# Expert-loop schedule: new order and placement of the hidden transposes, token transposes and scatter products between weight units, with new tile splits `DT` and `HR`

A Trainium2 kernel in raw Bass, reviewed for correctness before it was run.

## The reference

~~~python
import math
import jax, jax.numpy as jnp
from jax import lax
import numpy as np
D_MODEL = 1024
BATCH = 1
SEQ = 256
DEPTH = 1
DEC_BATCH = 1
DEC_SEQ = 512
PAST_LEN = 128
DIFF_HEADS = 4
DIFF_HEAD_DIM = 64
DIFF_WIDTH = DIFF_HEADS * 2 * DIFF_HEAD_DIM
NA_HEADS = 8
NA_HEAD_DIM = 64
NA_WIDTH = NA_HEADS * NA_HEAD_DIM
GRID_W = 64
NA_WIN_ROWS = 8
NA_WIN_COLS = 16
NA_QCB = NA_WIN_COLS
NA_KCB = 2 * NA_WIN_COLS
NA_NCB = GRID_W // NA_QCB
GATE_WIDTH = 2 * D_MODEL
IN_SPLITS = [DIFF_WIDTH, 2 * DIFF_WIDTH, 3 * DIFF_WIDTH, 3 * DIFF_WIDTH + NA_WIDTH, 3 * DIFF_WIDTH + 2 * NA_WIDTH, 3 * DIFF_WIDTH + 3 * NA_WIDTH]
IN_WIDTH = 3 * DIFF_WIDTH + 3 * NA_WIDTH + GATE_WIDTH
T5_BUCKETS = 32
T5_MAX_DIST = 128
Q_BLOCK = 128
N_EXPERTS = 16
EXPERT_FF = 2816
CAPACITY_FACTOR = 2
EPS = 1e-6
kernel_name = "hybrid_diffattn_natten_ec_encoder"
def rms_norm(x, g):
    x32 = x.astype(jnp.float32)
    y = x32 * lax.rsqrt(jnp.mean(x32 * x32, axis=-1, keepdims=True) + EPS)
    return (y * g.astype(jnp.float32)).astype(x.dtype)
def t5_bucket(rel):
    nb = T5_BUCKETS // 2
    max_exact = nb // 2
    side = jnp.where(rel > 0, nb, 0)
    n = jnp.abs(rel)
    nf = jnp.maximum(n, 1).astype(jnp.float32)
    large = max_exact + (jnp.log(nf / max_exact) / math.log(T5_MAX_DIST / max_exact) * (nb - max_exact)).astype(jnp.int32)
    large = jnp.minimum(large, nb - 1)
    return side + jnp.where(n < max_exact, n, large)
def diff_attention(q1, q2, k1, k2, v, lam, rel_bias):
    B, H, S, hd = q1.shape
    nb = S // Q_BLOCK
    kpos = jnp.arange(S, dtype=jnp.int32)
    table = rel_bias.astype(jnp.float32)
    def to_blocks(q):
        return jnp.moveaxis(q.reshape(B, H, nb, Q_BLOCK, hd), 2, 0)
    def block(args):
        qa, qb, i = args
        qpos = i * Q_BLOCK + jnp.arange(Q_BLOCK, dtype=jnp.int32)
        bias = jnp.transpose(table[t5_bucket(kpos[None, :] - qpos[:, None])], (2, 0, 1))
        p1 = jax.nn.softmax(jnp.einsum('bhqd,bhkd->bhqk', qa, k1).astype(jnp.float32) + bias, axis=-1)
        p2 = jax.nn.softmax(jnp.einsum('bhqd,bhkd->bhqk', qb, k2).astype(jnp.float32) + bias, axis=-1)
        a = (p1 - lam * p2).astype(v.dtype)
        return jnp.einsum('bhqk,bhke->bhqe', a, v)
    out = lax.map(block, (to_blocks(q1), to_blocks(q2), jnp.arange(nb, dtype=jnp.int32)))
    return jnp.moveaxis(out, 0, 2).reshape(B, H, S, v.shape[-1])
def na_column_structure():
    c = np.arange(GRID_W)
    col_start = np.clip(c - NA_WIN_COLS // 2, 0, GRID_W - NA_WIN_COLS).reshape(NA_NCB, NA_QCB)
    kblk_start = np.clip(np.arange(NA_NCB) * NA_QCB - NA_WIN_COLS // 2, 0, GRID_W - NA_KCB)
    kcol_idx = kblk_start[:, None] + np.arange(NA_KCB)[None, :]
    kc = kcol_idx[:, None, :]
    cs = col_start[:, :, None]
    col_valid = (kc >= cs) & (kc < cs + NA_WIN_COLS)
    dc = kc - c.reshape(NA_NCB, NA_QCB)[:, :, None]
    dc_idx = np.clip(dc + NA_WIN_COLS - 1, 0, 2 * NA_WIN_COLS - 2)
    return kcol_idx, col_valid, dc_idx
def neighborhood_attention(q, k, v, rpb):
    B, S, H, hd = q.shape
    rows = S // GRID_W
    wr = min(NA_WIN_ROWS, rows)
    kcol_idx, col_valid, dc_idx = na_column_structure()
    kg = k.reshape(B, rows, GRID_W, H, hd)
    vg = v.reshape(B, rows, GRID_W, H, hd)
    qg = jnp.moveaxis(q.reshape(B, rows, GRID_W, H, hd), 1, 0)
    table = rpb.astype(jnp.float32)
    mask = col_valid[:, :, None, :]
    def row_fn(args):
        q_row, r = args
        rs = jnp.clip(r - wr // 2, 0, rows - wr)
        k_blk = lax.dynamic_slice_in_dim(kg, rs, wr, axis=1)[:, :, kcol_idx]
        v_blk = lax.dynamic_slice_in_dim(vg, rs, wr, axis=1)[:, :, kcol_idx]
        qb = q_row.reshape(B, NA_NCB, NA_QCB, H, hd)
        logits = jnp.einsum('bjqhd,bwjkhd->bhjqwk', qb, k_blk).astype(jnp.float32)
        dr_idx = rs + jnp.arange(wr, dtype=jnp.int32) - r + (NA_WIN_ROWS - 1)
        bias = jnp.transpose(table[:, dr_idx][:, :, dc_idx], (0, 2, 3, 1, 4))
        logits = jnp.where(mask, logits + bias, -jnp.inf)
        p = jax.nn.softmax(logits, axis=(-2, -1)).astype(v.dtype)
        out = jnp.einsum('bhjqwk,bwjkhd->bjqhd', p, v_blk)
        return out.reshape(B, GRID_W, H, hd)
    out = lax.map(row_fn, (qg, jnp.arange(rows, dtype=jnp.int32)))
    return jnp.moveaxis(out, 0, 1).reshape(B, S, H, hd)
def token_mixer(x, lambda_init, norm_g, w_in, diff_qn, diff_kn, lq1, lk1, lq2, lk2, diff_subln, rel_bias,
                na_qn, na_kn, na_rpb, w_br_diff, w_br_na, w_out):
    B, S, _ = x.shape
    h = rms_norm(x, norm_g)
    proj = h @ w_in
    dq, dk, dv, nq, nk, nv, gates = jnp.split(proj, IN_SPLITS, axis=-1)
    dq = rms_norm(dq.reshape(B, S, DIFF_HEADS, 2, DIFF_HEAD_DIM), diff_qn) * (DIFF_HEAD_DIM ** -0.5)
    dk = rms_norm(dk.reshape(B, S, DIFF_HEADS, 2, DIFF_HEAD_DIM), diff_kn)
    q1 = jnp.transpose(dq[..., 0, :], (0, 2, 1, 3))
    q2 = jnp.transpose(dq[..., 1, :], (0, 2, 1, 3))
    k1 = jnp.transpose(dk[..., 0, :], (0, 2, 1, 3))
    k2 = jnp.transpose(dk[..., 1, :], (0, 2, 1, 3))
    dv = jnp.transpose(dv.reshape(B, S, DIFF_HEADS, 2 * DIFF_HEAD_DIM), (0, 2, 1, 3))
    f32 = jnp.float32
    lam = (jnp.exp(jnp.sum(lq1.astype(f32) * lk1.astype(f32))) - jnp.exp(jnp.sum(lq2.astype(f32) * lk2.astype(f32)))
           + lambda_init)
    o = diff_attention(q1, q2, k1, k2, dv, lam, rel_bias)
    o = rms_norm(o, diff_subln) * (1.0 - lambda_init)
    y_diff = jnp.transpose(o, (0, 2, 1, 3)).reshape(B, S, DIFF_WIDTH)
    nq = rms_norm(nq.reshape(B, S, NA_HEADS, NA_HEAD_DIM), na_qn) * (NA_HEAD_DIM ** -0.5)
    nk = rms_norm(nk.reshape(B, S, NA_HEADS, NA_HEAD_DIM), na_kn)
    nv = nv.reshape(B, S, NA_HEADS, NA_HEAD_DIM)
    y_na = neighborhood_attention(nq, nk, nv, na_rpb).reshape(B, S, NA_WIDTH)
    g_diff, g_na = jnp.split(jax.nn.sigmoid(gates), 2, axis=-1)
    merged = g_diff * (y_diff @ w_br_diff) + g_na * (y_na @ w_br_na)
    return x + merged @ w_out
def expert_choice_ffn(h, w_router, w_gate, w_up, w_down):
    B, S, D = h.shape
    n = B * S
    cap = CAPACITY_FACTOR * n // N_EXPERTS
    t = h.reshape(n, D)
    aff = jax.nn.softmax((t @ w_router).astype(jnp.float32), axis=-1)
    gate, idx = lax.top_k(aff.T, cap)
    def expert(args):
        wg, wu, wd, ix, g = args
        xe = t[ix]
        he = jax.nn.silu(xe @ wg) * (xe @ wu)
        return (he @ wd) * g[:, None].astype(he.dtype)
    ye = lax.map(expert, (w_gate, w_up, w_down, idx, gate))
    y = jnp.zeros((n, D), h.dtype).at[idx.reshape(-1)].add(ye.reshape(-1, D))
    return y.reshape(B, S, D)
def setup_inputs(seed: int = 0) -> dict:
    key = jax.random.key(seed)
    ks = jax.random.split(key, 24)
    f32 = jnp.float32
    def nrm(k, shape, scale):
        return scale * jax.random.normal(k, shape, f32)
    def gain(k, shape):
        return 1.0 + 0.02 * jax.random.normal(k, shape, f32)
    return {
        "x_prompt": nrm(ks[0], (BATCH, SEQ, D_MODEL), 1.0),
        "x_sample": nrm(ks[1], (DEC_BATCH, DEC_SEQ, D_MODEL), 1.0),
        "norm1_g": gain(ks[2], (DEPTH, D_MODEL)),
        "w_in": nrm(ks[3], (DEPTH, D_MODEL, IN_WIDTH), D_MODEL ** -0.5),
        "diff_q_norm": gain(ks[4], (DEPTH, DIFF_HEAD_DIM)),
        "diff_k_norm": gain(ks[5], (DEPTH, DIFF_HEAD_DIM)),
        "lambda_q1": nrm(ks[6], (DEPTH, DIFF_HEAD_DIM), 0.1),
        "lambda_k1": nrm(ks[7], (DEPTH, DIFF_HEAD_DIM), 0.1),
        "lambda_q2": nrm(ks[8], (DEPTH, DIFF_HEAD_DIM), 0.1),
        "lambda_k2": nrm(ks[9], (DEPTH, DIFF_HEAD_DIM), 0.1),
        "diff_subln_g": gain(ks[10], (DEPTH, 2 * DIFF_HEAD_DIM)),
        "rel_bias": nrm(ks[11], (T5_BUCKETS, DIFF_HEADS), 0.2),
        "na_q_norm": gain(ks[12], (DEPTH, NA_HEAD_DIM)),
        "na_k_norm": gain(ks[13], (DEPTH, NA_HEAD_DIM)),
        "na_rpb": nrm(ks[14], (DEPTH, NA_HEADS, 2 * NA_WIN_ROWS - 1, 2 * NA_WIN_COLS - 1), 0.2),
        "w_branch_diff": nrm(ks[15], (DEPTH, DIFF_WIDTH, D_MODEL), DIFF_WIDTH ** -0.5),
        "w_branch_na": nrm(ks[16], (DEPTH, NA_WIDTH, D_MODEL), NA_WIDTH ** -0.5),
        "w_out": nrm(ks[17], (DEPTH, D_MODEL, D_MODEL), D_MODEL ** -0.5),
        "norm2_g": gain(ks[18], (DEPTH, D_MODEL)),
        "w_router": nrm(ks[19], (DEPTH, D_MODEL, N_EXPERTS), D_MODEL ** -0.5),
        "w_expert_gate": nrm(ks[20], (DEPTH, N_EXPERTS, D_MODEL, EXPERT_FF), D_MODEL ** -0.5),
        "w_expert_up": nrm(ks[21], (DEPTH, N_EXPERTS, D_MODEL, EXPERT_FF), D_MODEL ** -0.5),
        "w_expert_down": nrm(ks[22], (DEPTH, N_EXPERTS, EXPERT_FF, D_MODEL), EXPERT_FF ** -0.5),
    }
def reference(x_prompt, x_sample, norm1_g, w_in, diff_q_norm, diff_k_norm, lambda_q1, lambda_k1, lambda_q2,
              lambda_k2, diff_subln_g, rel_bias, na_q_norm, na_k_norm, na_rpb, w_branch_diff, w_branch_na,
              w_out, norm2_g, w_router, w_expert_gate, w_expert_up, w_expert_down):
    def run(x):
        for l in range(DEPTH):
            lambda_init = 0.8 - 0.6 * math.exp(-0.3 * l)
            x = token_mixer(x, lambda_init, norm1_g[l], w_in[l], diff_q_norm[l], diff_k_norm[l],
                            lambda_q1[l], lambda_k1[l], lambda_q2[l], lambda_k2[l], diff_subln_g[l], rel_bias,
                            na_q_norm[l], na_k_norm[l], na_rpb[l], w_branch_diff[l], w_branch_na[l], w_out[l])
            x = x + expert_choice_ffn(rms_norm(x, norm2_g[l]), w_router[l], w_expert_gate[l],
                                      w_expert_up[l], w_expert_down[l])
        return x
    y_prompt = run(x_prompt)
    y_sample = run(x_sample)
    return (y_prompt, y_sample)
_drawn_inputs = setup_inputs
def setup_inputs(seed=0):
    import zlib
    import numpy as np
    out = dict(_drawn_inputs(seed))
    spreads = {}
    factors = {'norm1_g': 2.838,
     'diff_q_norm': 4.521,
     'diff_k_norm': 3.909,
     'lambda_q1': 3.732,
     'lambda_k2': 8.0,
     'diff_subln_g': 4.205,
     'na_q_norm': 8.0,
     'na_k_norm': 8.0,
     'na_rpb': 2.69,
     'norm2_g': 3.677}
    for name, (base, spread) in spreads.items():
        noise = np.random.default_rng([zlib.crc32(name.encode()), seed]).standard_normal(out[name].shape)
        drawn = base * np.exp(spread * noise) if base else spread * noise
        out[name] = __import__('jax').numpy.asarray(drawn.astype(out[name].dtype))
    for name, factor in factors.items():
        out[name] = (out[name] * factor).astype(out[name].dtype)
    return out
~~~

## The kernel before

This version passed the check below.

Parts that the change does not touch are left out, as marked.

~~~python
import math
from contextlib import ExitStack
import concourse.bass as bass
from concourse import mybir
P = 128
D = 1024
SP_, SS = 256, 512
N = SP_ + SS
NT = N // P
KD = D // P
HW = 512
FF = 2816
E = 16
HF = FF // 2
QF = FF // 4
QC = QF // 2
FT = HF // P
CP, CS = 2 * SP_ // E, 2 * SS // E
CAP = CP + CS
EPS = 1e-6
LAM0 = 0.8 - 0.6 * math.exp(0.0)
BW = 896
NA_ROWS = 15
GROUPS = [(0, 2), (2, 4)]
F32 = mybir.dt.float32
F32R = mybir.dt.float32r
I32 = mybir.dt.int32
ALU = mybir.AluOpType
ACT = mybir.ActivationFunctionType
AX = mybir.AxisListType
C_ID, C_MASK, C_TOK, C_SLOT, C_POW = 0, 128, 192, 198, 262
C_W = C_POW + 64
UNIT = 4 * 512
CHUNKS = []
for _stage, _kinds in (("pd", ("q", "k", "v")), ("pn", ("q", "k", "v")),
                       ("g", ("gate_d0", "br_d0", "gate_d1", "br_d1", "gate_n0", "br_n0", "gate_n1", "br_n1")),
                       ("o", ("out0", "out1"))):
    for _kind in _kinds:
        _at = CHUNKS[-1][2] + CHUNKS[-1][3] if CHUNKS else 0
        CHUNKS.append((_stage, _kind, _at, 1 if _kind[:2] == "br" else 2))
UNITS = CHUNKS[-1][2] + CHUNKS[-1][3]
XU = []
for _q in range(4):
    XU += [("gate", _q, 0), ("gate", _q, 1)]
    if _q == 2:
        XU += [("down", 0, _c) for _c in range(4)]
    XU += [("up", _q, 0), ("up", _q, 1)]
XU += [("down", 1, _c) for _c in range(4)]
NXU = len(XU)
XUNIT = 3 * D
DT = [(0, 3), (3, 3), (6, 3), (9, 2)]
HR = [(0, 4), (4, 4), (8, FT - 8)]
RAWS, SPLITS = 4, 3
def after(kind, part, c=1):
    return XU.index((kind, part, c))
MISC = {after("gate", 1): [("hidden", 0)],
        after("gate", 2): [("hidden", 1), ("hidden", 2)],
        after("down", 0, 3): [("scatter", _j) for _j in range(6)],
        after("gate", 3): [("hidden", 3)],
        after("up", 3): [("tokens", 0), ("tokens", 1)] + [("scatter", _j) for _j in range(6, 12)]
        + [("hidden", 4), ("hidden", 5)]}
USES = [(w, m) for w in sorted(MISC) for m in MISC[w]]
NU = len(USES)
PRE = 2
NH_ = sum(m[0] != "scatter" for _, m in USES)
def use_no(kind, i):
    return [m for _, m in USES].index((kind, i))
def encoder(nc, x_prompt, x_sample, norm1_g, w_in, diff_q_norm, diff_k_norm, lambda_q1, lambda_k1, lambda_q2,
            lambda_k2, diff_subln_g, rel_bias, na_q_norm, na_k_norm, na_rpb, w_branch_diff, w_branch_na, w_out,
            norm2_g, w_router, w_expert_gate, w_expert_up, w_expert_down, consts, t5_onehot, y_prompt, y_sample):
    ctx = ExitStack()
    with ctx:
        BASE = -(-nc.sbuf_base // 64) * 64
        def at(name, off, cols, parts=P, dt=F32):
            return nc.alloc_sbuf_tensor_at(name, [parts, cols], dt, offset=BASE + 4 * off)[:, :]
        def sem(name):
            return ctx.enter_context(nc.semaphore(name))
        cst = at("cst", 0, C_W)
        small = at("small", 328, 400)
        wrt_v = at("wrt", 728, KD * E).rearrange("p (k e) -> p k e", k=KD)
        idxf = at("idxf", 856, E + 1, CAP)
        gate_s = at("gate_s", 880, E + 1, CAP)
        idxi = at("idxi", 904, E + 1, CAP, I32)
        cur_f = at("cur_f", 928, 1, CAP)
        cur_g = at("cur_g", 936, 1, CAP)
        xv = at("x", 960, NT * D).rearrange("p (t d) -> p t d", t=NT)
        y_tok = {"diff": at("yd", 960, NT * HW).rearrange("p (t n) -> p t n", t=NT),
                 "na": at("yn", 960 + 3072, NT * HW).rearrange("p (t n) -> p t n", t=NT)}
        hTh = at("hT_high", 7104, 6144, dt=F32R).rearrange("p (k n) -> p k n", k=KD)
        hTl = at("hT_low", 13248, 6144, dt=F32R).rearrange("p (k n) -> p k n", k=KD)
        wraw = at("w_raw", 19392, 2 * UNIT).rearrange("p (b k n) -> p b k n", b=2, k=4)
        wh = at("w_high", 23488, 2 * UNIT, dt=F32R).rearrange("p (b k n) -> p b k n", b=2, k=4)
        wl = at("w_low", 27584, 2 * UNIT, dt=F32R).rearrange("p (b k n) -> p b k n", b=2, k=4)
        qT = at("qT", 31680, 3072).rearrange("p (c n) -> p c n", c=4)
        kT = at("kT", 34752, 3072).rearrange("p (c n) -> p c n", c=4)
        vv = at("v", 37824, 3072).rearrange("p (t n) -> p t n", t=NT)
        sT = at("s", 40896, 4096).rearrange("p (b m n) -> p b m n", b=4, m=2)
        sq = at("sq", 40896, 1024).rearrange("p (b n) -> p b n", b=2)
        qn = at("qn", 41920, 1024).rearrange("p (b n) -> p b n", b=2)
        bias = at("bias", 44992, 2 * BW).rearrange("p (b n) -> p b n", b=2)
        aT = at("aT", 46784, 1024).rearrange("p (b n) -> p b n", b=2)
        hn = at("hn", 31680, 2048).rearrange("p (b n) -> p b n", b=2)
        junk = at("junk", 33728, 1024)
        g1b = at("g1b", 37824, 1024)
        napad = at("napad", 47808, 128, 120)
        t5h = at("t5h", 47936, 1024, 32)
        t5b = at("t5b", 48960, 1024, 4)
        t5t = at("t5t", 49984, 4, 32)
        lamv = at("lamv", 50048, 256).rearrange("p (v d) -> p v d", v=4)
        yTh = at("yT_high", 31680, 3072, dt=F32R).rearrange("p (c n) -> p c n", c=4)
        yTl = at("yT_low", 34752, 3072, dt=F32R).rearrange("p (c n) -> p c n", c=4)
        mm_ = at("merged", 37824, NT * D).rearrange("p (t n) -> p t n", t=NT)
        sg_n = at("sig_na", 43968, NT * HW).rearrange("p (t n) -> p t n", t=NT)
        tn = at("tn", 7104, 2048).rearrange("p (b n) -> p b n", b=2)
        tT = at("tT", 9152, 2048).rearrange("p (b k n) -> p b k n", b=2, k=KD)
        g2b = at("g2b", 11200, 1024)
        G = at("G", 12224, 2048).rearrange("p (b e s) -> p b e s", b=2, e=E)
        rk = at("rk", 14272, 96).rearrange("p (t e) -> p t e", t=NT)
        R = at("R", 14368, 192).rearrange("p (t e c) -> p t e c", t=NT, c=2)
        junk2 = at("junk2", 19392, 1024)
        affT = at("affT", 48704, 768, E)
        work = at("work", 49472, 768, E)
        selT = at("selT", 50240, 768, E)
        cumT = at("cumT", 51008, 768, E)
        ones = at("ones", 51776, 512, E)
        xl = at("x_w_low", 7104, SPLITS * XUNIT, dt=F32R).rearrange("p (b n) -> p b n", b=SPLITS)
        xh = at("x_w_high", 16320, SPLITS * XUNIT, dt=F32R).rearrange("p (b n) -> p b n", b=SPLITS)
        xTh = at("xT_high", 25536, KD * CAP, dt=F32R)
        xTl = at("xT_low", 26304, KD * CAP, dt=F32R)
        hidh = at("hidden_high", 27072, FT * CAP, dt=F32R)
        hidl = at("hidden_low", 28128, FT * CAP, dt=F32R)
        yeh = at("y_high", 29184, D, CAP, dt=F32R)
        yel = at("y_low", 30208, D, CAP, dt=F32R)
        xraw = at("x_w_raw", 31680, RAWS * XUNIT).rearrange("p (b n) -> p b n", b=RAWS)
        scat = at("scatter_onehot", 43968, N, CAP, dt=F32R)
        xe = at("gathered", 44736, D, CAP)
        hid = at("hidden", 45760, HF, CAP)
        sg = at("silu", 47168, QF, CAP)
        iota_tok = at("iota_tok", 47872, N, CAP)
        ident = cst[:, C_ID:C_ID + 128]
        mask = cst[:, C_MASK:C_MASK + 64]
        tokid = cst[:, C_TOK:C_TOK + NT]
        slot1 = cst[:, C_SLOT:C_SLOT + 64]
        mhalf = cst[:, C_POW:C_POW + 64]
        ss = small[:, 0:32].rearrange("p (b n) -> p b n", b=4)
        rs = small[:, 32:64].rearrange("p (b n) -> p b n", b=4)
        nss = small[:, 64:70]
        nrs = small[:, 72:78]
        mx = small[:, 80:88].rearrange("p (b m) -> p b m", b=4)
        sm = small[:, 88:96].rearrange("p (b m) -> p b m", b=4)
        ri = small[:, 96:112].rearrange("p (b m) -> p b m", b=8)
        lam = small[:, 112:116]
        gains = small[:, 120:128]
        rmx = small[:, 128:134]
        rsm = small[:, 136:142]
        rrs = small[:, 144:150]
        m8 = small[0:E, 152:160]
        aff = small[:, 200:296].rearrange("p (t e) -> p t e", t=NT)
        PS = ctx.enter_context(nc.psum_tensor("PS", [P, 8, 512], F32))
        t5_dram = nc.dram_tensor("t5_dram", [4, 1024], F32, kind="Internal").ap()
        na_dram = nc.dram_tensor("na_dram", [120, 128], F32, kind="Internal").ap()
        t5_rep = nc.dram_tensor("t5_rep", [4, P, 1024], F32, kind="Internal").ap()
        na_rep = nc.dram_tensor("na_rep", [8, 64, NA_ROWS * 128], F32, kind="Internal").ap()
        t_dram = nc.dram_tensor("t_dram", [N, D], F32, kind="Internal").ap()
        s_x = [sem(f"x_loaded{t}") for t in range(NT)]
        s_cst = sem("constants_loaded")
        s_lamv = sem("lambdas_loaded")
        s_tab = sem("tables_loaded")
        s_nz = sem("na_pad_zeroed")
        s_nt = sem("na_table_in_pad")
        s_tm = sem("t5_rows_ready")
        s_tc = sem("t5_rows_in_sbuf")
        s_scr = sem("bias_rows_in_dram")
        s_rep = sem("bias_rows_replicated")
        s_b = [sem(f"bias_loaded{b}") for b in range(2)]
        s_bm = sem("bias_masked")
        s_pha = sem("act_done_with_stage")
        s_phd = sem("dve_done_with_stage")
        s_dv = sem("dve_chain")
        s_lam = sem("lambda_sums_ready")
        s_lae = sem("lambda_exps_ready")
        w_loaded = [sem(f"unit_loaded{b}") for b in range(2)]
        w_high = sem("unit_high_ready")
        w_split = sem("unit_split_ready")
        w_prod = sem("unit_tile_products")
        x_loaded = [sem(f"x_unit_loaded{b}") for b in range(RAWS)]
        x_high = sem("x_unit_high_ready")
        x_split = sem("x_unit_split_ready")
        x_used = sem("x_unit_used")
        sems = {}
        def S(stage, name):
            k = f"{stage}_{name}"
            if k not in sems:
                sems[k] = sem(k)
            return sems[k]
        chain_count = [0]
        def xsrc(a, b, t):
            return a[t * P:(t + 1) * P, :] if t < 2 else b[(t - 2) * P:(t - 1) * P, :]
        def items(heads):
            return [(h, qt, t0, nt) for h in range(heads) for (t0, nt) in GROUPS for qt in range(nt)]
        ATT = {"diff": items(4), "na": items(8)}
        HPI = NT
        def stage_done(eng, k):
            eng.wait_ge(s_pha, k)
            eng.wait_ge(s_phd, k)
        def product_done(eng, chunk, t):
            eng.wait_ge(w_prod, NT * (chunk[2] + chunk[3] - 1) + t + 1)
        def unit_width(w):
            return DT[XU[w][2]][1] * D if XU[w][0] == "down" else 4 * QF
        block = ctx.enter_context(nc.Block())
        @block.sync
        def _(sp):
            for t in range(NT):
                sp.dma_start(xv[:, t, :], xsrc(x_prompt, x_sample, t)).then_inc(s_x[t], 16)
            def src_of(stage, kind, u):
                if kind[:2] == "br":
                    src, c0 = {"d": w_branch_diff, "n": w_branch_na}[kind[3]], 512 * int(kind[4])
                elif stage == "o":
                    src, c0 = w_out, 512 * int(kind[3])
                elif stage == "g":
                    src, c0 = w_in, 6 * HW + {"d": 0, "n": D}[kind[5]] + 512 * int(kind[6])
                else:
                    src, c0 = w_in, HW * ({"pd": 0, "pn": 3}[stage] + "qkv".index(kind))
                return src[u * 512:(u + 1) * 512, c0:c0 + 512].rearrange("(k p) c -> p k c", p=P)
            for stage, kind, u0, nu in CHUNKS:
                for u in range(u0, u0 + nu):
                    if u >= 2:
                        sp.wait_ge(w_split, u - 1)
                    sp.dma_start(wraw[:, u % 2], src_of(stage, kind, u - u0)).then_inc(w_loaded[u % 2], 16)
                if kind == "out0":
                    sp.wait_ge(S("g", "yn_t"), NT)
                    for t in range(NT):
                        sp.dma_start(xv[:, t, :], xsrc(x_prompt, x_sample, t)).then_inc(s_x[t], 16)
            gate_src = w_expert_gate.rearrange("e (k p) f -> e p k f", p=P)
            up_src = w_expert_up.rearrange("e (k p) f -> e p k f", p=P)
            down_src = w_expert_down.rearrange("e (f p) d -> e p f d", p=P)
            stage_done(sp, 6)
            sp.wait_ge(S("o", "m_t"), 2 * NT)
            with sp.Fori(0, E) as e:
                for w, (kind, q, c) in enumerate(XU):
                    sp.wait_ge(x_split, e * NXU + w + 1)
                    b = w % RAWS
                    if kind == "down":
                        f0, nf = DT[c]
                        src = down_src[e, :, q * FT + f0:q * FT + f0 + nf, :]
                        dst = xraw[:, b, 0:nf * D].rearrange("p (f d) -> p f d", f=nf)
                    else:
                        src = (gate_src if kind == "gate" else up_src)[e, :, 4 * c:4 * c + 4, q * QF:(q + 1) * QF]
                        dst = xraw[:, b, 0:4 * QF].rearrange("p (k f) -> p k f", k=4)
                    sp.dma_start(dst, src).then_inc(x_loaded[b], 16)
            for t in range(NT):
                sp.wait_ge(S("x", "last_added"), 2 * t + 2)
                sp.dma_start(xsrc(y_prompt, y_sample, t), xv[:, t, :]).then_inc(S("x", "stored"), 16)
            sp.wait_ge(S("x", "stored"), 16 * NT)
        @block.gpsimd
        def _(pool):
            pool.dma_start(cst, consts).then_inc(s_cst, 16)
            pool.dma_start(g1b, norm1_g.to_broadcast((P, D))).then_inc(s_cst, 16)
            nc.gpsimd.memset(napad, 0.0).then_inc(s_nz, 1)
            for i, v in enumerate((lambda_q1, lambda_k1, lambda_q2, lambda_k2)):
                pool.dma_start(lamv[:, i, :], v.to_broadcast((P, 64))).then_inc(s_lamv, 16)
            for col, g, w in ((0, diff_q_norm, 64), (1, diff_k_norm, 64), (2, diff_subln_g, 128), (3, na_q_norm, 64),
# ... lines 263 to 336 left out
            for e in range(E + 1):
                if e == 1:
                    pool.wait_ge(S("x", "misc"), PRE)
                elif e > 1:
                    pool.wait_ge(S("x", "misc"), PRE + NU * (e - 2) + use_no("tokens", 1) + 1)
                col = min(e, E - 1) + 1
                pool.indirect_dma_start(xe, None, t_dram, bass.IndirectOffsetOnAxis(ap=idxi[:, col:col + 1], axis=0)
# ... lines 344 to 346 left out
        def _(pe):
# ... lines 348 to 388 left out
            def project(stage, k):
# ... lines 390 to 395 left out
                done_at, jt = [], 0
                for n, (c, u, t) in enumerate(steps):
                    chunk_product(chunks, c, u, t, hTh, hTl, bank_free)
                    if u == 1 and c < 2:
# ... lines 400 to 404 left out
            def attend(br, k):
                stage_done(pe, k)
                L = ATT[br]
# ... lines 408 to 449 left out
            def g_bank_free(c, t):
                if c > 0:
                    kind = chunks[c - 1][1]
                    pe.wait_ge(S("g", "sig" if kind[:4] == "gate" else "mul"), NT * ((c - 1) // 2) + t + 1)
            for c, u, t in chunk_steps(chunks):
                kind = chunks[c][1]
# ... lines 456 to 518 left out
            def transpose_tokens(q):
# ... lines 520 to 522 left out
                i.then_inc(S("x", "misc"), 1)
            def scatter(j, bank):
                t, half = divmod(j, 2)
                lhs = scat[:, t * P:(t + 1) * P]
# ... lines 527 to 534 left out
            xT = [a.rearrange("p (k s) -> p k s", k=KD) for a in (xTh, xTl)]
            hT = [a.rearrange("p (f s) -> p f s", f=FT) for a in (hidh, hidl)]
            with pe.Fori(0, E) as e:
                for w, (kind, q, c) in enumerate(XU):
                    b = w % SPLITS
                    pe.wait_ge(x_split, e * NXU + w + 1 + RAWS)
                    if kind == "down":
                        f0, nf = DT[c]
                        uh, ul = (a[:, b, 0:nf * D].rearrange("p (f d) -> p f d", f=nf) for a in (xh, xl))
                        if q == 0 and c == 0:
                            pe.wait_ge(S("x", "ye_low"), e + 1)
                        last_round = [r for r, (r0, rn) in enumerate(HR) if r0 < f0 + nf][-1]
                        pe.wait_ge(S("x", "misc_read"), e * NU + PRE + use_no("hidden", 3 * q + last_round) + 1)
                        for f in range(nf):
                            g = f0 + f
                            for half in range(2):
                                cols = slice(half * 512, (half + 1) * 512)
                                i = split_product(PS[0:CAP, 4 + half, :], hT[0][:, g, :], hT[1][:, g, :],
                                                  uh[:, f, cols], ul[:, f, cols], q == 0 and g == 0,
                                                  q == 1 and g == FT - 1)
                    else:
                        uh, ul = (a[:, b, 0:4 * QF].rearrange("p (k f) -> p k f", k=4) for a in (xh, xl))
                        if kind == "gate" and c == 0 and q > 0:
                            pe.wait_ge(S("x", "silu"), e * 4 + q)
                        b0 = 0 if kind == "gate" else 2
                        for k in range(4):
                            for half in range(2):
# ... lines 562 to 565 left out
                    i.then_inc(x_used, 1)
                    for what, j in MISC.get(w, []):
                        u = use_no(what, j)
                        pe.wait_ge(S("x", "misc_read"), e * NU + PRE + u - 1)
                        if what == "tokens":
                            if j == 0:
                                pe.wait_ge(S("x", "xe"), e * 16 + 32)
                            transpose_tokens(j)
                        elif what == "hidden":
                            h, r = divmod(j, 3)
                            f0, nf = HR[r]
                            need = 2 * h + (1 if (f0 + nf) * P <= QF else 2)
                            pe.wait_ge(S("x", "hidden"), e * 4 + need)
                            for f in range(nf):
                                i = nc.tensor.transpose(PS[:, 6 + u % 2, f * CAP:(f + 1) * CAP],
                                                        hid[:, (f0 + f) * P:(f0 + f + 1) * P], ident[0:CAP, 0:CAP])
                            i.then_inc(S("x", "misc"), 1)
                        else:
                            if j == 0:
                                pe.wait_ge(S("x", "onehot"), e + 1)
                            scatter(j, 6 + u % 2)
            pe.wait_ge(S("x", "onehot"), E + 1)
            pe.wait_ge(S("x", "ye_low"), E + 1)
            for j in range(12):
                pe.wait_ge(S("x", "misc_read"), E * NU + PRE + j - 1)
                scatter(j, 6 + j % 2)
        @block.scalar
        def _(act):
# ... lines 594 to 631 left out
            def project(stage, g0):
                chunks = [c for c in CHUNKS if c[0] == stage]
                jt = 0
                for c, (_, kind, u0, nu) in enumerate(chunks):
                    split_units(u0 + nu + 1)
                    for t in range(NT):
# ... lines 638 to 650 left out
            def attend(br):
                L = ATT[br]
# ... lines 653 to 693 left out
            chunks = [c for c in CHUNKS if c[0] == "g"]
            for c, (_, kind, u0, nu) in enumerate(chunks):
                if kind == "gate_n0":
                    for t in range(NT):
                        high_t("g", NT + t, yTh[:, :, t * P:(t + 1) * P], S("g", "yn_t"), t + 1)
                split_units(u0 + nu + 1)
                if kind[:4] == "gate":
                    half = int(kind[6])
                    for t in range(NT):
# ... lines 703 to 737 left out
            def misc_high(what, j, n, bank):
                act.wait_ge(S("x", "misc"), n)
                c0, w = (j * 4 * CAP, 4 * CAP) if what == "tokens" else (HR[j % 3][0] * CAP, HR[j % 3][1] * CAP)
                dst = xTh if what == "tokens" else hidh
                a_(dst[:, c0:c0 + w], PS[:, bank, 0:w], ACT.Copy).then_inc(S("x", "misc_high"), 1)
            for q in range(PRE):
                misc_high("tokens", q, q + 1, 6 + q)
            with act.Fori(0, E) as e:
                for w in range(NXU + 2):
                    if w < NXU:
                        act.wait_ge(x_loaded[w % RAWS], e * 16 * (NXU // RAWS) + 16 * (w // RAWS + 1))
                        act.wait_ge(x_used, e * NXU + w + 1)
                        n = unit_width(w)
                        a_(xh[:, w % SPLITS, 0:n], xraw[:, w % RAWS, 0:n], ACT.Copy).then_inc(x_high, 1)
# ... lines 752 to 757 left out
                    u = w - 2
                    if 0 <= u < NXU:
                        kind, q, c = XU[u]
                        if kind == "gate" and c == 1:
                            act.wait_ge(x_used, e * NXU + u + 1 + SPLITS)
                            if q > 0:
                                act.wait_ge(S("x", "hidden"), e * 4 + q)
                            a_(sg.rearrange("p (h f) -> p h f", h=2), PS[0:CAP, 0:2, 0:QC], ACT.Silu
                               ).then_inc(S("x", "silu"), 1)
                        for what, j in MISC.get(u, []):
                            if what != "scatter":
                                n = use_no(what, j)
                                misc_high(what, j, e * NU + PRE + n + 1, 6 + n % 2)
            act.wait_ge(S("x", "cur"), E + 1)
            act.wait_ge(x_used, NXU * E + SPLITS)
            for half in range(2):
                i = a_(yeh[:, half * 512:(half + 1) * 512], PS[0:CAP, 4 + half, :], ACT.Copy, scale=cur_g)
            i.then_inc(S("x", "ye_high"), 1)
        @block.vector
        def _(dve):
# ... lines 778 to 853 left out
            def project(stage):
                chunks = [c for c in CHUNKS if c[0] == stage]
                for c, (_, kind, u0, nu) in enumerate(chunks):
                    split_units(u0 + nu + 1)
                    for t in range(NT):
# ... lines 859 to 871 left out
            def attend(br):
                L = ATT[br]
# ... lines 874 to 948 left out
            chunks = [c for c in CHUNKS if c[0] == "g"]
            for c, (_, kind, u0, nu) in enumerate(chunks):
                if kind == "gate_n0":
                    for t in range(NT):
# ... lines 953 to 1039 left out
            def misc_low(what, j, n, n_high, bank):
                dve.wait_ge(S("x", "misc_high"), n_high)
                c0, w = (j * 4 * CAP, 4 * CAP) if what == "tokens" else (HR[j % 3][0] * CAP, HR[j % 3][1] * CAP)
                dh, dl = (xTh, xTl) if what == "tokens" else (hidh, hidl)
                low(dl[:, c0:c0 + w], PS[:, bank, 0:w], dh[:, c0:c0 + w]).then_inc(S("x", "misc_read"), 1)
            def slot_tables(e, val):
# ... lines 1046 to 1057 left out
            for q in range(PRE):
                misc_low("tokens", q, q + 1, q + 1, 6 + q)
            highs = [m for _, m in USES if m[0] != "scatter"]
            with dve.Fori(0, E) as e:
                slot_tables(e, e + 1)
                for w in range(NXU + 2):
                    if w < NXU:
                        n = unit_width(w)
                        dve.wait_ge(x_high, e * NXU + w + 1)
                        low(xl[:, w % SPLITS, 0:n], xraw[:, w % RAWS, 0:n], xh[:, w % SPLITS, 0:n]
                            ).then_inc(x_split, 1)
                    if w == 2:
                        result_low(e + 1)
                    u = w - 2
                    if 0 <= u < NXU:
                        kind, q, c = XU[u]
                        if kind == "up" and c == 1:
                            dve.wait_ge(x_used, e * NXU + u + 1 + SPLITS)
                            dve.wait_ge(S("x", "silu"), e * 4 + q + 1)
                            h0 = (q % 2) * QF
                            v.tensor_tensor(hid[:, h0:h0 + QF].rearrange("p (h f) -> p h f", h=2),
                                            sg.rearrange("p (h f) -> p h f", h=2), PS[0:CAP, 2:4, 0:QC], ALU.mult
                                            ).then_inc(S("x", "hidden"), 1)
                        for what, j in MISC.get(u, []):
                            n = use_no(what, j)
                            if what == "scatter":
                                t, half = divmod(j, 2)
                                dve.wait_ge(S("x", "misc"), e * NU + PRE + n + 1)
# ... lines 1086 to 1100 left out
_INS = ["x_prompt", "x_sample", "norm1_g", "w_in", "diff_q_norm", "diff_k_norm", "lambda_q1", "lambda_k1",
# ... lines 1102 to 1123 left out
def kernel(**inputs):
# ... lines 1125 to 1129 left out
    def give(name, a):
        arrays[name] = a
        args.append(nc.dram_tensor(name, a.shape, mybir.dt.from_np(a.dtype), kind="ExternalInput").ap())
# ... lines 1133 to 1138 left out
    args.append(nc.dram_tensor("out_prompt", (SP_, D), F32, kind="ExternalOutput").ap())
    args.append(nc.dram_tensor("out_sample", (SS, D), F32, kind="ExternalOutput").ap())
# ... lines 1141 to 1145 left out
~~~

## The change

The change spreads the small TensorE jobs that share PSUM banks 6 and 7 evenly over the weight units of each expert, so that TensorE no longer stops for a burst of scatters after one unit. The twelve scatter products of the previous expert go one apiece into units that carry no other job, starting at unit 2. The hidden transposes are issued as soon as their quarter is ready. `DT` and `HR` are recut so that each down unit needs as few hidden rounds as possible.

~~~diff
--- before.py
+++ after.py
@@ -47,19 +47,18 @@
     XU += [("up", _q, 0), ("up", _q, 1)]
 XU += [("down", 1, _c) for _c in range(4)]
 NXU = len(XU)
 XUNIT = 3 * D
-DT = [(0, 3), (3, 3), (6, 3), (9, 2)]
-HR = [(0, 4), (4, 4), (8, FT - 8)]
+DT = [(0, 2), (2, 3), (5, 3), (8, 3)]
+HR = [(0, 5), (5, 3), (8, 3)]
 RAWS, SPLITS = 4, 3
 def after(kind, part, c=1):
     return XU.index((kind, part, c))
-MISC = {after("gate", 1): [("hidden", 0)],
-        after("gate", 2): [("hidden", 1), ("hidden", 2)],
-        after("down", 0, 3): [("scatter", _j) for _j in range(6)],
-        after("gate", 3): [("hidden", 3)],
-        after("up", 3): [("tokens", 0), ("tokens", 1)] + [("scatter", _j) for _j in range(6, 12)]
-        + [("hidden", 4), ("hidden", 5)]}
+MISC = {after("gate", 1): [("hidden", 0)], after("gate", 2, 0): [("hidden", 1)], after("gate", 2): [("hidden", 2)],
+        after("gate", 3, 0): [("hidden", 3)], after("up", 3): [("tokens", 0)],
+        after("down", 1, 0): [("hidden", 4)], after("down", 1, 1): [("hidden", 5), ("tokens", 1)]}
+for _j, _w in enumerate([_w for _w in range(2, NXU) if _w not in MISC][:12]):
+    MISC[_w] = [("scatter", _j)]
 USES = [(w, m) for w in sorted(MISC) for m in MISC[w]]
 NU = len(USES)
 PRE = 2
 NH_ = sum(m[0] != "scatter" for _, m in USES)
~~~

## The check

The check is the build for the chip, then a run in the instruction-level simulator with its race detector on. The run must end, and the outputs must be finite and agree with the reference within bounds. The ways it can end:

A. it passes
B. a data race: two accesses to the same memory (SBUF, PSUM or DRAM) that nothing orders, a PSUM bank conflict among them
C. a semaphore race: a wait that different increments can meet, or an increment or clear that is not ordered with a wait and can change what the wait sees
D. deadlock or hang: instructions wait on each other for ever, whether the build finds the cycle, the simulator stops, or the run times out
E. NaN or inf turns up in an output or on the way
F. wrong values: finite, but they differ from the reference by more than the check allows
G. a read of memory that was never written or still holds another tile's data, or an access out of bounds
H. the build refuses the kernel: no space, an operand or instruction that the hardware rules do not allow, or a check of the builder such as low-precision accumulation
I. the chip stops the program with an error

## The review, before the run

**Schedule with numbers.** `XU` is unchanged at 24 units: up0 at 2–3, gate1 at 4–5, up1 at 6–7, gate2 at 8–9, down0 at 10–13, up2 at 14–15, gate3 at 16–17, up3 at 18–19, down1 at 20–23. The new `MISC` puts hidden 0 at 5, hidden 1 at 8, hidden 2 at 9, hidden 3 at 16, tokens 0 at 19, hidden 4 at 20, and hidden 5 then tokens 1 at 21. The scatters land at 2, 3, 4, 6, 7, 10–15 and 17. The list that the `for` walks is built once, so adding keys does not disturb it. `NU` stays 20 and `NH_` stays 8.

**Banks 6 and 7.** Use `u` waits for `misc_read` at `e * NU + PRE + u - 1`, which means use `u-2` has been read. `NU` is even, so parity holds across trips. `transpose_tokens(j)` takes no bank, so it presumably uses `6 + j`. Tokens 0 is use 16 (bank 6) and tokens 1 is use 19 (bank 7), so it agrees with the readers' `6 + n % 2`. Safe.

**Shapes.** Round `(0, 5)` is 480 columns, within one bank. `DT` covers 11 tiles with at most 3 per unit. Safe.

**Hidden rounds.** Round `(0, 5)` ends at 640 <= 704 and needs one quarter; the others need two. Hidden 1 after unit 8 waits for DVE iteration 9. That iteration needs ACT's split of unit 9, which needs only unit 6 used. Hidden 3 after 16 and hidden 4 after 20 work alike. No cycle found.

**Down units.** `last_round` gives 0, 0, 1, 2. Down1 unit 22 waits for use 17 and unit 23 for use 18; both were issued earlier. Overwritten `hidh` columns were last read by earlier TensorE work. Safe.

**Tokens.** Tokens 1 is now the last use, and no down unit waits for it. The next trip's gate 0 still waits for `x_split` of its own unit 0. DVE produces that after iteration 23, where tokens 1's low half is written. The gather's wait follows `use_no("tokens", 1)`. Safe.

**Scatter operands: least trust.** `scatter` multiplies `scat` by the previous expert's result in `yeh` and `yel`. DVE writes `yel` in `if w == 2: result_low(e + 1)`, which comes after the `low(...)` that increments `x_split` for unit 2. The in-loop scatter waits only for `onehot` at `e + 1` and for `misc_read`. The wait for `ye_low` sits at `if q == 0 and c == 0` in the down branch, unit 10.

Before the change the first scatter came after unit 13, so that wait covered it. Now scatter 0 comes after unit 2. In trip `e`, TensorE has by then observed:
- `x_split` = `24e + 3 + RAWS`, the split just before `result_low`;
- `onehot` = `e + 1`, apparently from `slot_tables` at the top of the trip;
- `misc_read` = `20e + 1`, from the previous trip.

None follows the write of `yel`. The `yeh` write on ACT may be exposed too, depending on its iteration in the omitted lines. Scatter 1 after unit 3 is covered, because the split of unit 3 follows `result_low` in DVE order. Only scatter 0 is bare, on every trip.

The Trainium skill's architecture page says engines run in parallel and are ordered only by semaphores. Unit 2's products probably take longer than two short DVE instructions, so the numbers may come out right, but nothing orders the read after the write. The one escape would be a `ye_low` wait inside the omitted body of `scatter`. The tail argues against it, since it writes `pe.wait_ge(S("x", "ye_low"), E + 1)` outside the function before calling it.

**Other reuse.** `scat`, `yeh` and `yel` are rewritten in the next trip, after scatter 11 at unit 17 has been observed through `misc` and `x_used`. Numerics keep the same products; only the timing of the adds moves.

Chances: A 0.12, B 0.78, C 0.02, D 0.03, E 0.01, F 0.02, G 0.01, H 0.01, I 0.00.
Forecast: B

## The result

The version failed with a data race.

~~~text
RaceCondition: Single-core race (core 0)
READ(y_high_103) without proper synchronization with prior op WRITE(y_high_103) which is Activation instruction #372, but this READ is only synchronized with Activation instructions through #371.
Prior Instruction I-5920 : ACT Activation wait:S[x_cur]>=R[Activation_tmp_5917] out=[dt.float32r@y_high_103_set:[[1024, 96], [1, 512]]] in=[dt.float32@PS_set+2048:[[4096, 96], [1, 512]], 0, dt.float32@cur_g_56_set:[[1, 96], [1, 1]], 0] func=ActivationFunctionType.Copy 
Current Instruction I-4333 :  PE Matmult wait:S[x_onehot]>=R[PE_tmp_4330] out=[dt.float32@PS_set+3072:[[4096, 128], [1, 512]]] in=[dt.float32r@y_high_103_set:[[1024, 96], [1, 512]], dt.float32r@scatter_onehot_106_set:[[768, 96], [1, 128]]] start_tensor_calc=True stop_tensor_calc=False tile_size=(128, 128) tile_position=(0, 0) 
~~~

## The repair

A later version passed the same check. Against the failing version:

~~~diff
--- before.py
+++ after.py
@@ -534,20 +534,18 @@
             xT = [a.rearrange("p (k s) -> p k s", k=KD) for a in (xTh, xTl)]
             hT = [a.rearrange("p (f s) -> p f s", f=FT) for a in (hidh, hidl)]
             with pe.Fori(0, E) as e:
                 for w, (kind, q, c) in enumerate(XU):
                     b = w % SPLITS
                     pe.wait_ge(x_split, e * NXU + w + 1 + RAWS)
                     if kind == "down":
                         f0, nf = DT[c]
                         uh, ul = (a[:, b, 0:nf * D].rearrange("p (f d) -> p f d", f=nf) for a in (xh, xl))
-                        if q == 0 and c == 0:
-                            pe.wait_ge(S("x", "ye_low"), e + 1)
                         last_round = [r for r, (r0, rn) in enumerate(HR) if r0 < f0 + nf][-1]
                         pe.wait_ge(S("x", "misc_read"), e * NU + PRE + use_no("hidden", 3 * q + last_round) + 1)
                         for f in range(nf):
                             g = f0 + f
                             for half in range(2):
                                 cols = slice(half * 512, (half + 1) * 512)
                                 i = split_product(PS[0:CAP, 4 + half, :], hT[0][:, g, :], hT[1][:, g, :],
                                                   uh[:, f, cols], ul[:, f, cols], q == 0 and g == 0,
                                                   q == 1 and g == FT - 1)
@@ -575,18 +573,19 @@
                             f0, nf = HR[r]
                             need = 2 * h + (1 if (f0 + nf) * P <= QF else 2)
                             pe.wait_ge(S("x", "hidden"), e * 4 + need)
                             for f in range(nf):
                                 i = nc.tensor.transpose(PS[:, 6 + u % 2, f * CAP:(f + 1) * CAP],
                                                         hid[:, (f0 + f) * P:(f0 + f + 1) * P], ident[0:CAP, 0:CAP])
                             i.then_inc(S("x", "misc"), 1)
                         else:
                             if j == 0:
+                                pe.wait_ge(S("x", "ye_low"), e + 1)
                                 pe.wait_ge(S("x", "onehot"), e + 1)
                             scatter(j, 6 + u % 2)
             pe.wait_ge(S("x", "onehot"), E + 1)
             pe.wait_ge(S("x", "ye_low"), E + 1)
             for j in range(12):
                 pe.wait_ge(S("x", "misc_read"), E * NU + PRE + j - 1)
                 scatter(j, 6 + j % 2)
         @block.scalar
         def _(act):
~~~

## Which parts matter

Each of these was run through the same check:

- only the part of the repair at lines 543 to 544 (from `if q == 0 and c == 0:`) of the failing version: failed with a data race, as before
- only the part of the repair at lines 584 to 584 (from `pe.wait_ge(S("x", "onehot"), e + 1)`) of the failing version: passed the check

## Why

**What moved.** Before the change, `MISC` put scatters 0 to 5 after `down` 0, c 3, which is unit 13. The new loop `for _j, _w in enumerate([_w for _w in range(2, NXU) if _w not in MISC][:12])` puts scatter 0 after unit 2. The wait for the result being scattered stayed in the down branch: `if q == 0 and c == 0:` then `pe.wait_ge(S("x", "ye_low"), e + 1)`. That unit is number 10. TensorE runs its code in order, so the wait covered the first scatter when that stood after unit 13, but not when it stands after unit 2.

**The access named.**
- The output `PS_set+3072` is bank 6, since 6 × 512 = 3072. The one-hot operand starts at column 0 and the `y_high` operand covers its first 512 columns. That is `scatter(0, 6)`: use 0, t = 0, half = 0.
- Its wait is `x_onehot` against a register, as in the loop. The tail compares with the constant `E + 1`, and waits for `ye_low` as well.
- The writer copies from `PS_set+2048`, which is bank 4, into the same half of `y_high`, scaled by `cur_g`. Its `x_cur` threshold is also a register, so it is the in-loop form of the copy that the ACT tail shows. Those in-loop lines are left out.

**Why nothing orders them.** When TensorE reaches scatter 0 in trip e, it has waited for:
- `x_split` at 24e + 3 + RAWS, the split of unit 2;
- `misc_read` at 20e + 1;
- `onehot` at e + 1.

The split of unit 2 waited for `x_high` at 24e + 3, which ACT's copy of unit 2 raises. So TensorE knows ACT's progress up to that copy and no further. The message fits: ordered through #371, not with #372. That #371 is the unit-2 copy and #372 the `y_high` write directly behind it is an inference, since the ACT lines are left out. DVE's `if w == 2: result_low(e + 1)`, after the same split, points to the same place.

`y_low` has the same gap, because `result_low` comes after the `low(...)` that raises `x_split` for unit 2. The tool stopped at the first operand.

**The repair.** The added line `pe.wait_ge(S("x", "ye_low"), e + 1)` before the `onehot` wait of scatter 0 is the whole cure. Run alone, it passed. It waits for the event that finishes the operands, with the threshold that unit 10 used, so it orders the read and does not merely quiet the tool. One wait at `j == 0` serves all twelve scatters, since TensorE is in order.

Removing the wait from the down branch cures nothing: run alone, it failed with a data race, as before. It is tidying. In every trip the new wait comes at unit 2, before unit 10, with the same value. It therefore also covers the down products, which overwrite the banks 4 and 5 that the result is read from.

**Not settled.** The runs do not show whether `y_low` alone would be reported, nor whether scatters 1 to 4, also ahead of unit 10, would be. By engine order the split of unit 3 appears to cover them (not run). The message does not name the trip.

## On a chip

It can do harm: the Trainium skill's architecture overview says engines run in parallel and are ordered only by semaphores, so scatter 0 could read `y_high` or `y_low` before the new result is in and add wrong rows. TensorE must first finish unit 2's products, which may usually give ACT and DVE enough time, but no chip run and no numerical result is shown, so how often it would go wrong is unknown.

## The review in hindsight

The forecast was right. The deciding step was asking what TensorE had observed when scatter 0 ran, and finding that the wait for `ye_low` "sits at `if q == 0 and c == 0` in the down branch, unit 10", while the scatter had moved to unit 2. Reading the tail, where the same wait stands outside `scatter`, was sound evidence against the escape through the omitted body.

The review built its case on `yel` and DVE's `result_low`, and said only that `yeh` "may be exposed too, depending on its iteration in the omitted lines". The tool reported `yeh`, written by ACT. Those ACT lines are left out, so the caution was fair, and the missing wait is the same for both operands.

Its statement that only scatter 0 is bare rests on engine order through the split of unit 3. It agrees with the printed code, but no run tests it separately.

## What to carry to other kernels

When work moves earlier in an in-order stream, list every wait it used to run behind, including waits written in another branch for another purpose, and check that each still comes first. For each operand, follow the waits that now precede the read back to the last instruction of the writing engine that they cover. A write just after that instruction is unordered, even if it usually finishes in time. Put the wait beside its first consumer: here that single line passed alone.
